# A change to a kernel

A Trainium2 kernel in raw Bass. Each change is traced through the code before it is run; then its result is given, and at the end why.

## The inputs

From the reference program:

~~~python
D_MODEL = 2048
BATCH = 1
SEQ = 512
DEPTH = 2
D_MIX = D_MODEL
N_GROUPS = 4
GROUP_W = D_MIX // N_GROUPS
ROPE_THETA = 500000.0
NORM_EPS = 1e-6
Q_BLOCK = 128
RW_HEAD = 64
RW_HEADS = GROUP_W // RW_HEAD
RW_DECAY_LORA = 32
RW_A_LORA = 32
RW_V_LORA = 32
RW_GN_EPS = 64e-5
RW_COLS = 3 * GROUP_W + RW_DECAY_LORA + RW_A_LORA
ML_HEADS = 4
ML_HEAD = GROUP_W // ML_HEADS
ML_CONV = 4
ML_CHUNK = 64
ML_COLS = 4 * GROUP_W + 2 * ML_HEADS
MLA_HEADS = 4
MLA_V = GROUP_W // MLA_HEADS
MLA_NOPE = 128
MLA_ROPE = 64
MLA_QK = MLA_NOPE + MLA_ROPE
MLA_Q_LORA = 384
MLA_KV_LORA = 256
MLA_COLS = MLA_Q_LORA + MLA_KV_LORA + MLA_ROPE
DA_HEADS = 4
DA_V = GROUP_W // DA_HEADS
DA_QK = DA_V // 2
DA_ROT = DA_QK // 4
DA_COLS = 3 * GROUP_W
IN_WIDTHS = (D_MIX, RW_COLS, ML_COLS, MLA_COLS, DA_COLS)
N_IN = sum(IN_WIDTHS)
kernel_name = 'hybrid_rwkv7_mlstm_mla_diffattn_parallel_heads'
~~~

The reference program's inputs, by name, type and shape:

~~~text
x: float32 [1, 512, 2048]
norm_g: float32 [2, 2048]
w_in: float32 [2, 2048, 7944]
w_out: float32 [2, 2048, 2048]
branch_beta: float32 [2, 4]
rw_mu: float32 [2, 1600]
rw_w0: float32 [2, 512]
rw_w_up: float32 [2, 32, 512]
rw_a0: float32 [2, 512]
rw_a_up: float32 [2, 32, 512]
rw_v0: float32 [1, 512]
rw_v_dn: float32 [1, 512, 32]
rw_v_up: float32 [1, 32, 512]
rw_k_k: float32 [2, 512]
rw_k_a: float32 [2, 512]
rw_r_k: float32 [2, 8, 64]
rw_ln_w: float32 [2, 512]
rw_ln_b: float32 [2, 512]
ml_conv_w: float32 [2, 4, 1024]
ml_conv_b: float32 [2, 1024]
ml_i_b: float32 [2, 4]
ml_f_b: float32 [2, 4]
ml_norm_g: float32 [2, 512]
mla_q_norm_g: float32 [2, 384]
mla_kv_norm_g: float32 [2, 256]
mla_w_q_b: float32 [2, 384, 768]
mla_w_kv_b: float32 [2, 256, 1024]
mla_q_g: float32 [2, 192]
mla_k_g: float32 [2, 192]
da_q_g: float32 [2, 64]
da_k_g: float32 [2, 64]
da_lq1: float32 [2, 64]
da_lk1: float32 [2, 64]
da_lq2: float32 [2, 64]
da_lk2: float32 [2, 64]
da_sub_g: float32 [2, 128]
~~~

## The kernel

This version passes the check below. Parts that the changes do not touch are left out, as marked.

~~~python
from contextlib import ExitStack
import math
import numpy as np
import concourse.bass as bass
from concourse import mybir
BF16 = mybir.dt.bfloat16
F32 = mybir.dt.float32
F32R = mybir.dt.float32r
ALU = mybir.AluOpType
ACT = mybir.ActivationFunctionType
AX = mybir.AxisListType.X
P = 128
D, T, DEPTH = 2048, 512, 2
NT = T // P
KT = D // P
G = 512
# ... lines 17 to 49 left out
OUT_PARTS = ((0, EARLY_K), (EARLY_K, KT))
OUT = [(4 * q + c, c, k, k == k0, k == k1 - 1) for q, (k0, k1) in enumerate(OUT_PARTS) for c in range(4) for k in range(k0, k1)]
TAIL = 4 * (len(OUT_PARTS) - 1)
EARLY = sum(q < TAIL for q, *_ in OUT)
ALL_STEPS = STEPS + len(OUT)
HI_FIRST, HI_LAST = 2 * KT, STEPS + EARLY + 4
N_RAW, N_SPLIT = 6, 4
Y_LOADS = STEPS - KT + 3 + N_RAW + N_SPLIT
def tiles_of(g):
    return 3 if g == G_MISC else 4
# ... lines 60 to 74 stand in the diff
                  ("ml_norm_g", 4), ("mla_q_norm_g", 3), ("mla_kv_norm_g", 2), ("mla_q_g", 2),
                  ("mla_k_g", 2), ("da_q_g", 1), ("da_k_g", 1), ("da_sub_g", 1), ("norm_g", 16),
                  ("gate_bias", 1), ("lambdas", 4)):
    COLS[_name] = _at
    _at += _n
N_PAR = _at
CONST = {}
_at = 0
for _name, _n in (("ident", P), ("ones", P), ("bones", P), ("eps", 2),
# ... lines 84 to 96 left out
def constants():
# ... lines 98 to 101 left out
    put("ident", np.eye(P))
    put("ones", np.ones((P, P)))
    same = r // 64 == q // 64
# ... lines 105 to 151 left out
    def put(name, layer, values, at=0):
# ... lines 153 to 168 left out
        for at, name in ((0, "ml_i_b"), (32, "ml_f_b")):
# ... lines 170 to 174 left out
def planned():
# ... lines 176 to 184 left out
    for k in range(4, KT):
        place("begin", 0, k)
    place("to_misc", through=G_MISC)
    for name in ("la_first", "la_sums", "la_v"):
# ... lines 189 to 242 left out
def build(nc, a, out):
    with ExitStack() as ctx:
# ... lines 245 to 283 left out
        ps = ctx.enter_context(nc.psum_tensor("ps", [P, 4, 512], F32))
# ... lines 285 to 288 left out
        ident, ones, bones = const("ident"), const("ones"), const("bones")
# ... lines 290 to 315 left out
        with nc.Block() as block:
# ... lines 317 to 333 left out
            def _(dve):
# ... lines 335 to 341 left out
                nc.vector.tensor_copy(mask_ident, ident).then_inc(s_flags, 1)
# ... lines 343 to 346 left out
        rw_lora = rg(T + 1)
        rw_in = rg(2, T + 1)
        rw_v = rg(4, T + 1)
# ... lines 350 to 359 left out
        rw_abv = rg(NT, 2, P)
        rw_bnT, rw_ktT, rw_vT = rg(NT, P), rg(NT, P), rg(NT, P)
        rw_gb, rw_gk = rg(8, P), rg(8, P)
# ... lines 363 to 368 left out
        rw_xt, rw_x, rw_y, rw_pu = r2(8, 64), r2(8, 64), r2(8, 64), r2(8, P)
# ... lines 370 to 394 left out
        la_v = rg(NT, G)
# ... lines 396 to 418 left out
        da_o, da_osq, da_ors = da_rsk, rg(T), rg(T)
# ... lines 420 to 435 left out
        ml_s = rg(NT, T)
        ml_h, ml_den, ml_sq = rg(T), rg(T), rg(T)
# ... lines 438 to 486 left out
        s_rw_factors = sem("rw_factors")
        s_rw_turned = sem("rw_turned")
# ... lines 489 to 497 left out
        s_rw_x_ready = sem("rw_x_ready")
        s_rw_levelled = sem("rw_levelled")
        s_rw_level_masked = sem("rw_level_masked")
        s_rw_x_mm = sem("rw_x_mm")
        s_rw_xt_mm = sem("rw_xt_mm")
        s_rw_x_stepped = sem("rw_x_stepped")
        s_rw_xt_stepped = sem("rw_xt_stepped")
# ... lines 505 to 511 left out
        s_rw_carried = sem("rw_carried")
        s_rw_y_whole = sem("rw_y_whole")
        s_rw_mean = sem("rw_mean")
# ... lines 515 to 526 left out
        s_la_sums = sem("la_sums")
# ... lines 528 to 565 left out
        s_da_sums = sem("da_sums")
# ... lines 567 to 569 left out
        s_da_half = sem("da_half")
# ... lines 571 to 592 left out
        with nc.Fori(0, DEPTH) as layer:
            with nc.Block() as block:
# ... lines 595 to 636 left out
                def _(pe):
# ... lines 638 to 665 left out
                    def out_product(n, i, bank):
                        _, _, k, first, last_k = OUT[n - STEPS]
                        w1, w2 = w_hi[:, n % N_SPLIT, :], w_lo[:, n % N_SPLIT, :]
                        y1, y2 = h_hi[:, k, i * P:(i + 1) * P], h_lo[:, k, i * P:(i + 1) * P]
# ... lines 670 to 693 left out
                    def fill(name, h=0, j=0):
                        for n, m in PLAN[name, h, j]:
                            (project if n < STEPS else out_early)(n, m)
# ... lines 697 to 718 left out
                    for half in (slice(0, 64), slice(64, P)):
# ... lines 720 to 724 left out
                    fill("la_sums")
# ... lines 726 to 733 left out
                    fill("la_v")
                    pe.wait_ge(s_la_v_copied, NT)
                    def turn_probs(n, probs, pt, v, h, name):
                        for j in range(NT):
                            for i in range(j, NT):
                                last = turn(ps[:, j, i * P:(i + 1) * P], probs[:, i, j * P:(j + 1) * P], ident)
# ... lines 740 to 746 left out
                    for h in range(HEADS):
# ... lines 748 to 751 left out
                        own = slice(64 * (h % 2), 64 * (h % 2) + 64)
# ... lines 753 to 759 left out
                        fill("la_heads", h)
# ... lines 761 to 763 left out
                        for i in range(NT):
                            qs = slice(i * P, (i + 1) * P)
                            mm(ps[:, 3, i:i + 1], la_hsq[:, 0, qs], ones[:, 0:1], start=True, stop=False)
                            last = mm(ps[:, 3, i:i + 1], la_hsq[own, 1, qs], ones[own, 0:1], start=False, stop=True)
                        last.then_inc(s_la_sums, 1)
                        if h % 2 == 0:
                            for half in (slice(0, 64), slice(64, P)):
                                last = mm(ps[half, 1, :], rot_mla[half, :], la_qp[half, :], start=True, stop=True)
                            last.then_inc(s_la_turned_pe, 1)
                        fill("la_qk", h)
                        pe.wait_ge(s_la_scaled, h + 2)
                        for i in range(NT):
                            qs, ks = slice(i * P, (i + 1) * P), slice(0, (i + 1) * P)
                            mm(ps[:, i, ks], la_q[:, qs], la_k[:, ks], start=True, stop=False)
                            mm(ps[:, i, ks], la_qp[own, qs], la_kp[own, ks], start=False, stop=False)
                            mm(ps[:, i, qs], mask_ident, neg, start=False, stop=True).then_inc(s_scores_mm, 1)
                        fill("la_probs", h)
                        pe.wait_ge(s_probs_ready, h + 1)
                        turn_probs(h, la_p, la_pt, la_v, h, "la_turned")
                        if h == 0:
                            fill("to_z_la")
                        fill("la_gate", h)
                    fill("to_k")
                    fill("rw_first")
# ... lines 788 to 790 left out
                    for j in range(4):
                        last = mm(ps[64:96, 0, :], rw_vdn[:, j, :], rw_v[:, j, 1:T + 1], start=(j == 0), stop=(j == 3))
# ... lines 793 to 795 left out
                    for hp in range(4):
                        if hp:
                            pe.wait_ge(s_y_ready, 4 + hp)
                        cols = slice(hp * P, (hp + 1) * P)
                        mm(ps[:, 0, :], rw_wup[0:32, cols], rw_lora[0:32, 1:T + 1], start=True, stop=True)
                        mm(ps[:, 1, :], rw_wup[32:64, cols], rw_lora[32:64, 1:T + 1], start=True, stop=True)
                        mm(ps[:, 2, :], rw_vup[64:96, cols], rw_vd[64:96, :], start=True, stop=True
                           ).then_inc(s_rw_lora_mm, 1)
                        fill("rw_lora", hp)
                        pe.wait_ge(s_rw_kk_sq, hp + 1)
                        mm(ps[:, 3, :], bones, rw_sq, start=True, stop=True).then_inc(s_rw_kk_sum, 1)
                        fill("rw_factors", hp)
                        pe.wait_ge(s_rw_factors, hp + 1)
                        for i in range(NT):
                            turn(ps[:, 0, i * P:(i + 1) * P], rw_ar[:, i, 0, :], ident)
                            turn(ps[:, 1, i * P:(i + 1) * P], rw_bn[:, i * P:(i + 1) * P], ident)
                            turn(ps[:, 2, i * P:(i + 1) * P], rw_kt[:, i * P:(i + 1) * P], ident)
                        mm(ps[:, 3, :], bones, rw_sq, start=True, stop=True).then_inc(s_rw_turned, 1)
                        fill("rw_turned", hp)
                        pe.wait_ge(s_rw_turned_copied, 3 * hp + 3)
                        for i in range(NT):
                            last = turn(ps[:, 0, i * P:(i + 1) * P], rw_v[:, hp, 1 + i * P:1 + (i + 1) * P], ident)
                        last.then_inc(s_rw_v_turned, 1)
                        fill("rw_v", hp)
                        pe.wait_ge(s_rw_v_copied, hp + 1)
                        halves = (slice(0, 64), slice(64, P))
                        for f, factor in enumerate((rw_beta, rw_kappa)):
                            if f:
                                pe.wait_ge(s_rw_bonus_ready, hp + 1)
                            for i in range(NT):
                                for c, chunk in enumerate(halves):
                                    for h, half in enumerate(halves):
                                        last = mm(ps[chunk, 2 * f + h, i * P:(i + 1) * P],
                                                  factor[half, i * P + 64 * c:i * P + 64 * c + 64],
                                                  rw_ar[half, i, :, chunk], start=True, stop=True)
# ... lines 831 to 841 stand in the diff
                            for i in range(NT):
                                for q in halves:
                                    last = mm(ps[q, 2 + h, i * 64:(i + 1) * 64], rw_gk[q, 4 * h + i, 0:64],
# ... lines 845 to 880 stand in the diff
                                              start=True, stop=True)
                            last.then_inc(s_rw_pu_mm, 1)
                        fill("rw_pu", hp)
                        pe.wait_ge(s_rw_pu_ready, 2 * hp + 2)
                        quarters = [(c, q, h, half) for c, q in enumerate(halves) for h, half in enumerate(halves)]
                        for i in range(NT):
                            own, fed = slice(i * 64, (i + 1) * 64), slice(256 + i * 64, 256 + (i + 1) * 64)
                            for c, q, h, half in quarters:
                                mm(ps[half, 2 + c, own], rw_pu[q, 4 * h + i, 0:64], rw_gb[q, 4 * h + i, 64:P],
                                   start=True, stop=True)
                            for c, q, h, half in quarters:
                                mm(ps[half, 2 + c, fed], rw_vT[q, i, half], rw_gk[q, 4 * h + i, 64:P],
                                   start=True, stop=False)
                            for c, q, h, half in quarters:
                                mm(ps[half, 2 + c, fed], rw_pu[q, 4 * h + i, 64:P], rw_gb[q, 4 * h + i, 64:P],
                                   start=False, stop=True)
                        for i in range(NT):
# ... lines 898 to 900 left out
                            for c, q, h, half in quarters:
                                mm(ps[half, c, i * P + 64:(i + 1) * P], rw_ktT[q, i, half], rw_vT[q, i, half],
# ... lines 903 to 909 left out
                        for c in range(1, NCH - 1):
                            if c > 1:
                                pe.wait_ge(s_rw_state_ready, (NCH - 2) * hp + c - 1)
                            for h in range(2):
                                half = slice(64 * h, 64 * h + 64)
# ... lines 915 to 920 left out
                        for c in range(NCH):
                            for h in range(2):
                                half = slice(64 * h, 64 * h + 64)
# ... lines 924 to 927 left out
                        fill("rw_carried", hp)
                        pe.wait_ge(s_rw_y_whole, hp + 1)
                        mm(ps[:, 0, :], bones, rw_yl, start=True, stop=True).then_inc(s_rw_mean, 1)
                        fill("rw_mean", hp)
# ... lines 932 to 935 left out
                        fill("rw_gate", hp)
                    fill("to_mlo")
                    fill("ml_first")
# ... lines 939 to 945 left out
                    for h in range(HEADS):
# ... lines 947 to 951 left out
                        fill("ml_qk", h)
# ... lines 953 to 958 left out
                        fill("ml_s", h)
# ... lines 960 to 962 left out
                        for i in range(NT):
                            mm(ps[:, 0, i * P:T], ml_v[:, i, h * P:(h + 1) * P], ml_s[:, i, i * P:T],
                               start=(i == 0), stop=(i == NT - 1))
                        for i in range(NT):
                            last = mm(ps[:, 1, i * P:T], ones, ml_s[:, i, i * P:T],
# ... lines 968 to 971 left out
                        fill("ml_h", h)
                        pe.wait_ge(s_ml_h_sq, h + 1)
                        mm(ps[:, 2, :], ones, ml_sq, start=True, stop=True).then_inc(s_ml_h_sum, 1)
                        fill("ml_gate", h)
# ... lines 976 to 978 left out
                    fill("da_first")
                    for h in range(HEADS):
# ... lines 981 to 991 left out
                        fill("da_sums", h)
# ... lines 993 to 1014 left out
                        mm(ps[:, 1, :], ones, da_osq, start=True, stop=True).then_inc(s_da_osum_mm, 1)
# ... lines 1016 to 1028 left out
                def _(act):
                    counts = [0]
                    def link(ins):
                        counts[0] += 1
                        ins.then_inc(s_act_order, 1)
                        act.wait_ge(s_act_order, counts[0])
                    def evacuate(g, m):
# ... lines 1036 to 1039 left out
                        if g == G_DAV:
                            nc.scalar.activation(da_v[:, m, :], ps_proj[:, m, :], ACT.Copy).then_inc(s_proj_copied, 1)
# ... lines 1042 to 1045 left out
                        nc.scalar.activation(stage[0:rows, m, :], ps_proj[0:rows, m, :], ACT.Copy).then_inc(s_proj_copied, 1)
# ... lines 1047 to 1054 left out
                    def fill(name, h=0, j=0):
                        for n, m in PLAN[name, h, j]:
                            if n < STEPS and n % KT == KT - 1:
                                evacuate(n // KT, m)
                            if m == tiles_of(n // KT if n < STEPS else 0) - 1 and n + N_SPLIT < HI_FIRST:
                                high_part(n + N_SPLIT)
# ... lines 1061 to 1084 left out
                    nc.scalar.activation(rs_b, ps_proj[:, 0, :], ACT.Copy).then_inc(s_rs_ready, 1)
                    for k in range(KT):
                        act.wait_ge(s_h_scaled, k + 1)
                        nc.scalar.activation(h_hi[:, k, :], h_whole[:, k % 4, :], ACT.Copy).then_inc(s_h_hi_ready, 1)
                        if k < N_SPLIT:
                            high_part(k)
                        if k > 3:
                            fill("begin", 0, k)
# ... lines 1093 to 1104 left out
                    fill("la_first")
# ... lines 1106 to 1111 left out
                    fill("la_sums")
                    for i in range(NT):
                        act.wait_ge(s_la_v_mm, i + 1)
                        nc.scalar.activation(la_v[:, i, :], ps[:, i, :], ACT.Copy).then_inc(s_la_v_copied, 1)
                    fill("la_v")
                    def copy_turned(n, pt, name):
                        act.wait_ge(s_probs_turned, n + 1)
                        for j in range(NT):
                            nc.scalar.activation(pt[:, j, j * P:T], ps[:, j, j * P:T], ACT.Copy).then_inc(s_probs_t_copied, 1)
                        fill(name, n % HEADS)
                    for h in range(HEADS):
# ... lines 1123 to 1127 left out
                        link(nc.scalar.activation(la_q, ps[:, 0, :], ACT.Copy, scale=col("mla_q_g")))
                        if h % 2 == 0:
                            link(nc.scalar.activation(la_qp, ps[:, 1, :], ACT.Copy, scale=col("mla_q_g", 1)))
                        nc.scalar.activation(la_k, ps[:, 2, :], ACT.Copy, scale=col("mla_k_g")).then_inc(s_la_heads_copied, 1)
                        fill("la_heads", h)
# ... lines 1133 to 1136 left out
                        fill("la_qk", h)
# ... lines 1138 to 1140 left out
                        fill("la_probs", h)
                        if h:
                            tanh_z(h, la_z, la_e)
                        copy_turned(h, la_pt, "la_turned")
# ... lines 1145 to 1150 left out
                        fill("la_gate", h)
# ... lines 1152 to 1164 left out
                    act.dma_start(rw_lora[0:64, 1:T + 1], p_dram[KPE_LORA, 64:P]).then_inc(s_rw_first_loaded, 16)
                    act.dma_start(rw_v[:, 0:2, 1:T + 1], p_dram[4 * G_V:4 * G_V + 2].rearrange("j p t -> p j t")).then_inc(s_rw_first_loaded, 16)
                    act.dma_start(rw_v[:, 2:4, 1:T + 1], p_dram[4 * G_V + 2:4 * G_V + 4].rearrange("j p t -> p j t")).then_inc(s_rw_first_loaded, 16)
# ... lines 1168 to 1171 left out
                    fill("rw_first")
                    act.wait_ge(s_rw_shifted, 1)
                    nc.scalar.activation(rw_lora[0:32, 1:T + 1], rw_lora[0:32, 1:T + 1], ACT.Tanh).then_inc(s_rw_lora_tanh, 1)
                    for hp in range(4):
# ... lines 1176 to 1179 left out
                        fill("rw_lora", hp)
# ... lines 1181 to 1188 left out
                        fill("rw_factors", hp)
# ... lines 1190 to 1192 left out
                            act.dma_start(rw_in[:, 1, 1:T + 1], p_dram[4 * G_K + hp + 1]).then_inc(s_rw_rk_loaded, 16)
                        nc.scalar.activation(rw_abv[:, :, :, 0:64], ps[:, 0, :].rearrange("p (i h k) -> p i h k", i=NT, h=2), ACT.Copy).then_inc(s_rw_turned_copied, 1)
                        nc.scalar.activation(rw_bnT, ps[:, 1, :].rearrange("p (i c) -> p i c", i=NT), ACT.Copy).then_inc(s_rw_turned_copied, 1)
                        nc.scalar.activation(rw_ktT, ps[:, 2, :].rearrange("p (i c) -> p i c", i=NT), ACT.Copy).then_inc(s_rw_turned_copied, 1)
                        fill("rw_turned", hp)
                        act.wait_ge(s_rw_v_turned, hp + 1)
                        nc.scalar.activation(rw_vT, ps[:, 0, :].rearrange("p (i c) -> p i c", i=NT), ACT.Copy).then_inc(s_rw_v_copied, 1)
                        fill("rw_v", hp)
                        fill("rw_gram", hp)
# ... lines 1202 to 1207 stand in the diff
                        fill("rw_x", hp)
                        for lv in range(len(LEVELS)):
                            fill("rw_level", hp, lv)
                        fill("rw_levels", hp)
                        for h in range(2):
                            act.wait_ge(s_rw_pu_mm, 2 * hp + h + 1)
                            nc.scalar.activation(rw_pu[:, 4 * h:4 * h + 4, :], ps[:, h, :].rearrange("p (i c) -> p i c", i=NT), ACT.Copy).then_inc(s_rw_pu_ready, 1)
                        fill("rw_pu", hp)
                        act.wait_ge(s_rw_local, hp + 1)
                        for q in range(2):
                            nc.scalar.activation(rw_st[:, 1 + q:NCH + 1:2, :], ps[:, q, :].rearrange("p (i s c) -> p i s c", i=NT, s=2)[:, :, 1, :], ACT.Copy).then_inc(s_rw_h_copied, 1)
                        fill("rw_local", hp)
# ... lines 1220 to 1222 left out
                        fill("rw_carried", hp)
                        fill("rw_mean", hp)
# ... lines 1225 to 1230 left out
                        fill("rw_gate", hp)
# ... lines 1232 to 1252 left out
                    for h in range(HEADS):
                        if h == 0:
                            fill("ml_first")
# ... lines 1256 to 1266 left out
                        fill("ml_qk", h)
# ... lines 1268 to 1271 left out
                        fill("ml_s", h)
# ... lines 1273 to 1277 left out
                        fill("ml_h", h)
                        act.wait_ge(s_ml_h_sum, h + 1)
                        rstd(ml_rs, ps[:, 2, :], P, EPS).then_inc(s_ml_h_rs, 1)
                        fill("ml_gate", h)
# ... lines 1282 to 1286 left out
                    def square_qk(h):
                        act.wait_ge(s_da_loaded, 32 * (h + 1))
                        link(nc.scalar.activation(da_sq, da_in, ACT.Square))
                        link(nc.scalar.activation(da_g[:, 0, :], da_in[:, 0, :], ACT.Copy, scale=col("da_q_g")))
                        nc.scalar.activation(da_g[:, 1, :], da_in[:, 1, :], ACT.Copy, scale=col("da_k_g")).then_inc(s_da_squared, 1)
# ... lines 1292 to 1304 left out
                    fill("da_first")
                    for h in range(HEADS):
# ... lines 1307 to 1310 left out
                        if h == 0:
                            fill("da_sums", h)
                        for half in range(2):
                            if half and h == 0:
                                fill("da_scores", h)
# ... lines 1316 to 1319 left out
                        if h == 0:
                            fill("da_half", h)
# ... lines 1322 to 1327 left out
                        nc.scalar.activation(da_osq, ps[:, 0, :], ACT.Square).then_inc(s_da_osq_ready, 1)
# ... lines 1329 to 1353 left out
                def _(dve):
                    counts = [0]
                    v = nc.vector
                    def link(ins):
                        counts[0] += 1
                        ins.then_inc(s_dve_order, 1)
                        dve.wait_ge(s_dve_order, counts[0])
                    MUL, ADD, SUB, MAX, MIN = ALU.mult, ALU.add, ALU.subtract, ALU.max, ALU.min
                    def gate(n, j, z, e, yo, y):
# ... lines 1363 to 1371 left out
                        if n < EARLY_K:
                            link(v.tensor_copy(e.bitcast(F32R), yo))
                            v.tensor_tensor(yo.bitcast(F32R), yo, e, SUB).then_inc(s_y_halves, 1)
# ... lines 1375 to 1386 left out
                    v.tensor_tensor(rs_diag, ident[:, None, :].to_broadcast([P, NT, P]), rs_x[:, :, None].to_broadcast([P, NT, P]), MUL).then_inc(s_rs_diag, 1)
# ... lines 1388 to 1394 left out
                    for k in range(KT):
# ... lines 1396 to 1398 left out
                        v.tensor_tensor(h_lo[:, k, :], h_whole[:, k % 4, :], h_hi[:, k, :].bitcast(F32), SUB).then_inc(s_h_split, 1)
# ... lines 1400 to 1411 left out
                    link(v.tensor_tensor(neg_lam, lam2[:, 1:2], lam2[:, 0:1], SUB))
                    link(v.tensor_tensor(neg_lam, neg_lam, lam_init, SUB))
# ... lines 1414 to 1417 left out
                    for h in range(HEADS):
                        own = slice(64 * (h % 2), 64 * (h % 2) + 64)
# ... lines 1420 to 1423 left out
                        link(v.tensor_tensor(la_kp[own, :], la_per[own, :], la_rsk[own, :], MUL))
# ... lines 1425 to 1434 left out
                        for i in range(NT):
                            ins = v.tensor_scalar(la_p[:, i, 0:(i + 1) * P], la_p[:, i, 0:(i + 1) * P], la_sum[:, i:i + 1], None, MUL)
                            if i == NT - 1:
                                ins.then_inc(s_probs_ready, 1)
                            else:
                                link(ins)
                        dve.wait_ge(s_pv_done, h + 1)
                        gate(h, 2, la_z, la_e, la_yo, ps[:, 0, :])
                    def shift(x, mu, rows_=slice(0, P)):
                        link(v.tensor_tensor(rw_d[rows_, :], x[rows_, 0:T], x[rows_, 1:T + 1], SUB))
# ... lines 1445 to 1448 left out
                    link(v.memset(rw_lora[0:64, 0:1], 0.0))
                    link(v.memset(rw_in[:, :, 0:1], 0.0))
                    link(v.memset(rw_v[:, :, 0:1], 0.0))
                    dve.wait_ge(s_rw_first_loaded, 16 * 8)
                    shift(rw_lora, col("rw_mu", 12), slice(0, 64)).then_inc(s_rw_shifted, 1)
                    dve.wait_ge(s_rw_shifted, 1)
                    for j in range(4):
                        ins = shift(rw_v[:, j, :], col("rw_mu", 8 + j))
                        if j < 3:
                            link(ins)
                    ins.then_inc(s_rw_v_shifted, 1)
                    dve.wait_ge(s_rw_vdn_mm, 1)
                    v.tensor_copy(rw_vd[64:96, :], ps[64:96, 0, :]).then_inc(s_rw_vd_ready, 1)
                    for hp in range(4):
                        r, k, vv = rw_in[:, 0, 1:T + 1], rw_in[:, 1, 1:T + 1], rw_v[:, hp, 1:T + 1]
                        dve.wait_ge(s_rw_rk_loaded, 32 * (hp + 1))
                        for x, mu in ((rw_in[:, 0, :], col("rw_mu", hp)), (rw_in[:, 1, :], col("rw_mu", 4 + hp))):
                            link(v.tensor_tensor(rw_kf, x[:, 0:T], x[:, 1:T + 1], SUB))
# ... lines 1467 to 1473 left out
                        v.tensor_tensor(rw_cm, rw_c, decay, SUB).then_inc(s_rw_decay, 1)
                        dve.wait_ge(s_rw_decay, hp + 1)
                        link(v.tensor_tensor(decay, v_first[:, hp, :], vv, SUB))
# ... lines 1477 to 1500 left out
                        by_chunk_rows = "p (i c) -> p i c"
                        for f, (dst, mask) in enumerate(((rw_gb, mask_b), (rw_gk, mask_k))):
                            dve.wait_ge(s_rw_gram, 2 * hp + f + 1)
                            for h in range(2):
                                ins = v.tensor_tensor(dst[:, 4 * h:4 * h + 4, :], ps[:, 2 * f + h, :].rearrange(by_chunk_rows, i=NT), mask[:, None, :].to_broadcast([P, NT, P]), MUL)
                                if f and h:
                                    ins.then_inc(s_rw_gram_masked, 1)
                                else:
                                    link(ins)
                            if f == 0:
                                link(v.tensor_tensor(rw_xt, rw_gb[:, :, 0:64], level1[:, None, :].to_broadcast([P, 8, 64]), MUL))
                                v.tensor_tensor(rw_xt, eye64[:, None, :].to_broadcast([P, 8, 64]), rw_xt, SUB).then_inc(s_rw_xt_first, 1)
# ... lines 1513 to 1528 stand in the diff
                        link(v.tensor_copy(rw_yl.rearrange("p (i c t) -> p c i t", i=NT, c=2), ps[:, 2:4, 256:512].rearrange("p c (i t) -> p c i t", i=NT)))
                        link(v.tensor_tensor(rw_wli, eye64[:, None, :].to_broadcast([P, NCH, 64]), last_w, MUL))
                        dve.wait_ge(s_rw_h_copied, 2 * hp + 2)
                        for q in range(2):
                            link(v.tensor_tensor(rw_gt[:, q:NCH:2, :], rw_wli[:, q:NCH:2, :], ps[:, q, :].rearrange("p (i s c) -> p i s c", i=NT, s=2)[:, :, 0, :], ADD))
                        v.memset(rw_st[:, 0, :], 0.0).then_inc(s_rw_local_ready, 1)
                        for c in range(1, NCH - 1):
                            dve.wait_ge(s_rw_state_mm, (NCH - 2) * hp + c)
                            for h in range(2):
                                half = slice(64 * h, 64 * h + 64)
                                ins = v.tensor_tensor(rw_st[half, c + 1, :], rw_st[half, c + 1, :], ps[half, h, c * 64:(c + 1) * 64], ADD)
                                if h:
                                    ins.then_inc(s_rw_state_ready, 1)
                                else:
                                    link(ins)
                        dve.wait_ge(s_rw_carried, hp + 1)
                        for h in range(2):
                            half = slice(64 * h, 64 * h + 64)
                            ins = v.tensor_tensor(rw_yl[half, :], rw_yl[half, :], ps[half, 2 + h, :], ADD)
                            if h:
                                ins.then_inc(s_rw_y_whole, 1)
                            else:
                                link(ins)
# ... lines 1552 to 1559 left out
                        gates, forget = slice(0, 36), slice(32, 36)
# ... lines 1561 to 1565 left out
                        if hp == 1:
                            dve.wait_ge(s_ml_gate_log, 1)
                            link(v.scalar_tensor_tensor(out=ml_sg[forget, :], in0=ml_gt[forget, :], scalar=0.0, in1=ml_sg[forget, :], op0=MIN, op1=SUB))
# ... lines 1569 to 1573 left out
                    def convolve(h):
                        dve.wait_ge(s_ml_qk_loaded, 32 * (h + 1))
                        for s, n in ((0, h), (1, 4 + h)):
                            link(v.tensor_scalar(ml_acc[:, s, :], ml_in[:, s, 3:T + 3], col("ml_conv_w", 24 + n), col("ml_conv_b", n), MUL, ADD))
                            for tap in (2, 1, 0):
                                ins = v.scalar_tensor_tensor(out=ml_acc[:, s, :], in0=ml_in[:, s, tap:tap + T], scalar=col("ml_conv_w", 8 * tap + n), in1=ml_acc[:, s, :], op0=MUL, op1=ADD)
                                if s and not tap:
                                    ins.then_inc(s_ml_conv, 1)
                                else:
                                    link(ins)
                    convolve(0)
                    for h in range(HEADS):
                        dve.wait_ge(s_ml_u_mm, h + 1)
                        link(v.tensor_tensor_scan(ml_m, carry, ps[:, 0, :], 0.0, MUL, MAX))
                        link(v.scalar_tensor_tensor(out=ml_nf, in0=ps[:, 1, :], scalar=-1.0, in1=ml_m, op0=MUL, op1=SUB))
                        for i in range(NT):
                            ins = v.tensor_scalar(ml_w[:, i, i * P:T], ml_m[:, i * P:T], ml_ucol[:, i, h:h + 1], 0.0, SUB, MAX)
                            if i == NT - 1:
                                ins.then_inc(s_ml_max, 1)
                            else:
                                link(ins)
# ... lines 1595 to 1598 left out
                        for i in range(NT):
                            link(v.scalar_tensor_tensor(out=ml_s[:, i, i * P:T], in0=ps[:, i, i * P:T], scalar=0.25 * float(P) ** -0.5, in1=ml_w[:, i, i * P:T], op0=MUL, op1=MUL))
                            ins = v.tensor_tensor(ml_s[:, i, i * P:(i + 1) * P], ml_s[:, i, i * P:(i + 1) * P], causal, MUL)
                            if i == NT - 1:
                                ins.then_inc(s_ml_s_ready, 1)
                            else:
                                link(ins)
# ... lines 1606 to 1611 left out
                        link(v.tensor_tensor(ml_h, ps[:, 0, :], ml_den, MUL))
                        v.tensor_tensor(ml_sq, ml_h, ml_h, MUL).then_inc(s_ml_h_sq, 1)
                        dve.wait_ge(s_ml_o_tanh, h + 1)
                        dve.wait_ge(s_ml_h_rs, h + 1)
                        link(v.scalar_tensor_tensor(out=ml_h, in0=ml_h, scalar=half_ml_g[:, h:h + 1], in1=ml_rs, op0=MUL, op1=MUL))
                        link(v.scalar_tensor_tensor(out=ml_h, in0=ml_oe, scalar=1.0, in1=ml_h, op0=ADD, op1=MUL))
                        gate(8 + h, 1, ml_z, ml_e, ml_yo, ml_h)
                    def split_y(k, y):
                        link(v.tensor_copy(h_hi[:, k, :], y))
                        v.tensor_tensor(h_lo[:, k, :], y, h_hi[:, k, :].bitcast(F32), SUB).then_inc(s_y_split, 1)
# ... lines 1622 to 1628 left out
                    def fill(name, h=0, j=0):
                        for n, i in PLAN[name, h, j]:
                            if n >= STEPS:
                                q, _, _, _, last_k = OUT[n - STEPS]
                                if last_k:
                                    if q == 0 and i == 0:
                                        dve.wait_ge(s_x_prefetched, 16)
                                    add_tile(q, i, ps_proj)
                    dve.wait_ge(s_da_first_loaded, 16)
                    for h in range(HEADS):
# ... lines 1639 to 1647 left out
                        for f in range(2):
# ... lines 1649 to 1655 left out
                            for i in (2 * f, 2 * f + 1):
                                b, ks = 2 * (i % 2), slice(0, (i + 1) * P)
                                link(v.tensor_scalar(da_a[:, i, ks], da_p[:, b, ks], da_sum[:, b:b + 1], None, MUL))
                                ins = v.scalar_tensor_tensor(out=da_a[:, i, ks], in0=da_p[:, b + 1, ks], scalar=da_sum[:, b + 1:b + 2], in1=da_a[:, i, ks], op0=MUL, op1=ADD)
                                if i % 2:
                                    ins.then_inc(s_da_half, 1)
# ... lines 1662 to 1698 left out
~~~

## The check

Each version is built for the chip and then run in the instruction-level simulator with its race detector on. The run must end, and the outputs must be finite and agree with the reference within bounds. A version can fail by a data race, a semaphore race, a deadlock, NaN or inf, wrong values, a read of memory that it has not written, or a refusal by the build. The simulator fills memory that was never written with NaN and refuses most reads of bytes that still belong to an earlier tile.

## Change 1, to the kernel above

~~~diff
--- before.py
+++ after.py
@@ -60,15 +60,15 @@
 PROJ_TILES = [(n, m) for n in range(STEPS) for m in range(tiles_of(n // KT))]
 OUT_TILES = [(n, m) for n in range(STEPS, STEPS + EARLY) for m in range(4)]
 FILL = dict(
-    begin=4, la_first=36, la_sums=17, la_v=4, la_heads=(7, 7, 7, 7), la_qk=(11, 10, 11, 10),
-    la_probs=(12, 12, 13, 10), la_turned=(3, 3, 3, 3), la_gate=(4, 4, 4, 4),
-    rw_first=8, rw_lora=(10, 9, 9, 9), rw_factors=(30, 36, 36, 31), rw_turned=(4, 4, 4, 4), rw_v=(2, 2, 2, 2),
+    begin=4, la_first=36, la_sums=18, la_v=4, la_heads=(7, 7, 7, 7), la_qk=(12, 11, 12, 11),
+    la_probs=(13, 13, 13, 13), la_turned=(3, 3, 3, 3), la_gate=(4, 4, 4, 4),
+    rw_first=8, rw_lora=(10, 9, 9, 9), rw_factors=(31, 36, 36, 32), rw_turned=(4, 4, 4, 4), rw_v=(2, 2, 2, 2),
     rw_gram=(4, 4, 4, 4), rw_x=(2, 2, 2, 2), rw_level=(1, 1, 1, 1), rw_levels=(1, 1, 1, 1),
     rw_pu=(1, 1, 1, 1), rw_local=(5, 5, 5, 5), rw_state=(1, 1, 1, 1), rw_state_last=(1, 1, 1, 1),
-    rw_carried=(2, 2, 2, 2), rw_mean=(3, 3, 3, 3), rw_gate=(12, 14, 14, 12),
-    ml_first=28, ml_qk=(17, 10, 10, 10), ml_s=(8, 7, 6, 6), ml_h=(14, 14, 12, 11), ml_gate=(11, 12, 12, 12),
-    da_first=8, da_sums=(15, 8, 8, 8), da_scores=(6, 5, 5, 5), da_half=(13, 14, 17, 17), da_turned=(3, 3, 3, 3),
-    da_osq=(2, 4, 2, 2), da_gate=(8, 8, 8, 8))
+    rw_carried=(2, 2, 2, 2), rw_mean=(3, 3, 3, 3), rw_gate=(13, 14, 13, 12),
+    ml_first=27, ml_qk=(17, 10, 10, 10), ml_s=(8, 7, 7, 6), ml_h=(14, 14, 12, 11), ml_gate=(12, 12, 12, 12),
+    da_first=17, da_sums=(16, 10, 10, 10), da_scores=(8, 6, 6, 6), da_half=(13, 15, 18, 18), da_turned=(3, 3, 3, 3),
+    da_osq=(3, 4, 3, 3), da_gate=(9, 10, 10, 10))
 COLS, _at = {}, 0
 for _name, _n in (("rw_mu", 13), ("rw_w0", 4), ("rw_a0", 4), ("rw_v0", 4), ("rw_k_k", 4), ("rw_k_a", 4),
                   ("rw_r_k", 4), ("rw_ln_w", 4), ("rw_ln_b", 4), ("ml_conv_w", 32), ("ml_conv_b", 8),
@@ -831,11 +831,15 @@
                             last.then_inc(s_rw_gram, 1)
                         fill("rw_gram", hp)
                         pe.wait_ge(s_rw_xt_first, hp + 1)
-                        for h in range(2):
-                            for i in range(NT):
-                                for q in halves:
-                                    last = mm(ps[q, h, i * 64:(i + 1) * 64], rw_xt[q, 4 * h + i, :], ident[q, q],
-                                              start=True, stop=True)
+                        swapped = ((halves[0], halves[1]), (halves[1], halves[0]))
+                        for i in range(NT):
+                            for q in halves:
+                                mm(ps[q, 0, i * 64:(i + 1) * 64], rw_xt[q, i, :], ident[q, q], start=True, stop=True)
+                        for i in range(NT):
+                            for q, o in swapped:
+                                mm(ps[q, 1, i * 64:(i + 1) * 64], rw_xt[q, 4 + i, :], ident[q, q], start=True, stop=True)
+                                last = mm(ps[o, 0, 256 + i * 64:256 + (i + 1) * 64], ident[q, q], rw_xt[q, 4 + i, :],
+                                          start=True, stop=True)
                         last.then_inc(s_rw_xt_turned, 1)
                         pe.wait_ge(s_rw_gram_masked, hp + 1)
                         for h in range(2):
@@ -845,36 +849,48 @@
                                               rw_vT[q, i, 64 * h:64 * h + 64], start=True, stop=True)
                         last.then_inc(s_rw_x_first, 1)
                         fill("rw_x", hp)
-                        pe.wait_ge(s_rw_x_ready, 4 * hp + 4)
+                        pe.wait_ge(s_rw_x_ready, 5 * hp + 5)
                         n_levels = len(LEVELS)
                         for lv in range(n_levels):
-                            for h in range(2):
-                                if lv:
-                                    pe.wait_ge(s_rw_x_stepped, 2 * ((n_levels - 1) * hp + lv - 1) + h + 1)
+                            if lv:
+                                pe.wait_ge(s_rw_x_stepped, (n_levels - 1) * hp + lv)
+                            for i in range(NT):
+                                own = slice(i * 64, (i + 1) * 64)
+                                for q, o in swapped:
+                                    mm(ps[q, 0, own], rw_gb[q, i, 0:64], rw_x[q, i, :], start=True, stop=True)
+                                    last = mm(ps[o, 2, own], rw_gb[q, 4 + i, 0:64], rw_x[q, 4 + i, :],
+                                              start=True, stop=True)
+                            last.then_inc(s_rw_levelled, 1)
+                            fill("rw_level", hp, lv)
+                            pe.wait_ge(s_rw_level_masked, n_levels * hp + lv + 1)
+                            if lv:
+                                pe.wait_ge(s_rw_xt_stepped, n_levels * hp + lv)
+                            if lv < n_levels - 1:
                                 for i in range(NT):
-                                    for q in halves:
-                                        last = mm(ps[q, 2 * h, i * 64:(i + 1) * 64], rw_gb[q, 4 * h + i, 0:64],
-                                                  rw_x[q, 4 * h + i, :], start=True, stop=True)
-                                last.then_inc(s_rw_levelled, 1)
-                            fill("rw_level", hp, lv)
-                            for h in range(2):
-                                pe.wait_ge(s_rw_level_masked, 2 * (n_levels * hp + lv) + h + 1)
-                                if lv:
-                                    pe.wait_ge(s_rw_xt_stepped, 2 * (n_levels * hp + lv - 1) + h + 1)
-                                if lv < n_levels - 1:
-                                    for i in range(NT):
+                                    fed = slice(256 + i * 64, 256 + (i + 1) * 64)
+                                    for q, o in swapped:
+                                        mm(ps[q, 0, fed], rw_xt[q, i, :], rw_y[q, i, :], start=True, stop=True)
+                                        last = mm(ps[o, 2, fed], rw_xt[q, 4 + i, :], rw_y[q, 4 + i, :],
+                                                  start=True, stop=True)
+                                last.then_inc(s_rw_x_mm, 1)
+                                for i in range(NT):
+                                    own = slice(i * 64, (i + 1) * 64)
+                                    for h in range(2):
                                         for q in halves:
-                                            last = mm(ps[q, 2 * h, 256 + i * 64:256 + (i + 1) * 64], rw_xt[q, 4 * h + i, :],
-                                                      rw_y[q, 4 * h + i, :], start=True, stop=True)
-                                    last.then_inc(s_rw_x_mm, 1)
+                                            last = mm(ps[q, 2 * h + 1, own], rw_y[q, 4 * h + i, :], rw_xt[q, 4 * h + i, :],
+                                                      start=True, stop=True)
+                            else:
                                 for i in range(NT):
-                                    for q in halves:
-                                        last = mm(ps[q, 2 * h + 1, i * 64:(i + 1) * 64], rw_y[q, 4 * h + i, :],
-                                                  rw_xt[q, 4 * h + i, :], start=True, stop=True)
-                                last.then_inc(s_rw_xt_mm, 1)
+                                    own = slice(i * 64, (i + 1) * 64)
+                                    for q, o in swapped:
+                                        mm(ps[q, 1, own], rw_y[q, i, :], rw_xt[q, i, :], start=True, stop=True)
+                                        mm(ps[o, 3, own], ident[q, q], rw_xt[q, 4 + i, :], start=True, stop=False)
+                                        last = mm(ps[o, 3, own], rw_y[q, 4 + i, :], rw_xt[q, 4 + i, :],
+                                                  start=False, stop=True)
+                            last.then_inc(s_rw_xt_mm, 1)
                         fill("rw_levels", hp)
                         for h in range(2):
-                            pe.wait_ge(s_rw_xt_stepped, 2 * (n_levels * hp + n_levels - 1) + h + 1)
+                            pe.wait_ge(s_rw_xt_stepped, n_levels * (hp + 1))
                             for i in range(NT):
                                 for q in halves:
                                     last = mm(ps[q, h, i * P:(i + 1) * P], rw_xt[q, 4 * h + i, :], rw_abv[q, i, h, :],
@@ -1202,6 +1218,7 @@
                         act.wait_ge(s_rw_xt_turned, hp + 1)
                         for h in range(2):
                             nc.scalar.activation(rw_x[:, 4 * h:4 * h + 4, :], ps[:, h, 0:256].rearrange("p (i c) -> p i c", i=NT), ACT.Copy).then_inc(s_rw_x_ready, 1)
+                        nc.scalar.activation(rw_xt[:, 4:8, :], ps[:, 0, 256:512].rearrange("p (i c) -> p i c", i=NT), ACT.Copy).then_inc(s_rw_x_ready, 1)
                         act.wait_ge(s_rw_x_first, hp + 1)
                         for h in range(2):
                             nc.scalar.activation(rw_abv[:, :, h, 64:P], ps[:, 2 + h, 0:256].rearrange("p (i c) -> p i c", i=NT), ACT.Copy).then_inc(s_rw_x_ready, 1)
@@ -1513,16 +1530,27 @@
                         n_levels = len(LEVELS)
                         for lv in range(n_levels):
                             level_mask = levels[:, lv * 64:(lv + 1) * 64][:, None, :].to_broadcast([P, NT, 64])
-                            for h in range(2):
-                                dve.wait_ge(s_rw_levelled, 2 * (n_levels * hp + lv) + h + 1)
-                                v.tensor_tensor(rw_y[:, 4 * h:4 * h + 4, :], ps[:, 2 * h, 0:256].rearrange(by_chunk_rows, i=NT), level_mask, MUL).then_inc(s_rw_level_masked, 1)
-                            for h in range(2):
-                                j = slice(4 * h, 4 * h + 4)
-                                if lv < n_levels - 1:
-                                    dve.wait_ge(s_rw_x_mm, 2 * ((n_levels - 1) * hp + lv) + h + 1)
-                                    v.tensor_tensor(rw_x[:, j, :], rw_x[:, j, :], ps[:, 2 * h, 256:512].rearrange(by_chunk_rows, i=NT), SUB).then_inc(s_rw_x_stepped, 1)
-                                dve.wait_ge(s_rw_xt_mm, 2 * (n_levels * hp + lv) + h + 1)
-                                v.tensor_tensor(rw_xt[:, j, :], rw_xt[:, j, :], ps[:, 2 * h + 1, 0:256].rearrange(by_chunk_rows, i=NT), SUB).then_inc(s_rw_xt_stepped, 1)
+                            y0, y1 = rw_y[:, 0:4, :], rw_y[:, 4:8, :]
+                            m0, m1 = (ps[:, b, 0:256].rearrange(by_chunk_rows, i=NT) for b in (0, 2))
+                            dve.wait_ge(s_rw_levelled, n_levels * hp + lv + 1)
+                            link(v.tensor_tensor(y0, m0, level_mask, MUL))
+                            v.scalar_tensor_tensor(out=y1, in0=m1, scalar=1.0 if lv < n_levels - 1 else -1.0, in1=level_mask, op0=MUL, op1=MUL).then_inc(s_rw_level_masked, 1)
+                            if lv < n_levels - 1:
+                                dve.wait_ge(s_rw_x_mm, (n_levels - 1) * hp + lv + 1)
+                                for h in range(2):
+                                    j = slice(4 * h, 4 * h + 4)
+                                    ins = v.tensor_tensor(rw_x[:, j, :], rw_x[:, j, :], ps[:, 2 * h, 256:512].rearrange(by_chunk_rows, i=NT), SUB)
+                                    if h:
+                                        ins.then_inc(s_rw_x_stepped, 1)
+                                    else:
+                                        link(ins)
+                            dve.wait_ge(s_rw_xt_mm, n_levels * hp + lv + 1)
+                            t0, t1 = (ps[:, b, 0:256].rearrange(by_chunk_rows, i=NT) for b in (1, 3))
+                            link(v.tensor_tensor(rw_xt[:, 0:4, :], rw_xt[:, 0:4, :], t0, SUB))
+                            if lv < n_levels - 1:
+                                v.tensor_tensor(rw_xt[:, 4:8, :], rw_xt[:, 4:8, :], t1, SUB).then_inc(s_rw_xt_stepped, 1)
+                            else:
+                                v.tensor_copy(rw_xt[:, 4:8, :], t1).then_inc(s_rw_xt_stepped, 1)
                         dve.wait_ge(s_rw_local, hp + 1)
                         chunks_ar = rw_ar[:, :, 1, :].rearrange("p i (c t) -> p c i t", c=2)
                         link(v.tensor_tensor(chunks_ar, chunks_ar, ps[:, 2:4, 0:256].rearrange("p c (i t) -> p c i t", i=NT), ADD))
~~~

### Trace

1. Hunks in order.
- FILL: counts of projection/output steps per PE slot change; PLAN is derived from them.
- PE turn: head 0 of `rw_xt` is turned into bank 0. Head 1 is turned into bank 1, plus an unturned copy into `ps[o, 0, 256:512]` on the opposite partitions.
- PE levels: one increment per level on `s_rw_levelled` and `s_rw_xt_mm`, and one on `s_rw_x_mm` at each level but the last; head 1's bank 2 outputs go to `ps[o, 2, ...]`. The last level writes `ps[o, 3, own]` from two matmuls. Waits are renumbered.
- ACT: a fifth `s_rw_x_ready` increment, copying bank 0 columns 256:512 to `rw_xt[:, 4:8, :]`.
- DVE: one mask increment per level, y1 by `scalar_tensor_tensor`, one `s_rw_x_stepped` at each level but the last and one `s_rw_xt_stepped` per level, and `tensor_copy` at the last level.

2. FILL totals. la_sums +1, la_qk +4, la_probs +5, rw_factors +2, rw_gate 0, ml_first -1, ml_s +1, ml_gate +1, da_first +9, da_sums +7, da_scores +5, da_half +3, da_osq +3, da_gate +7: 47 more slots. The consumer `planned()` and the output waits are mostly left out, so whether surplus slots are dropped cannot be read. PE, ACT and DVE all walk the same PLAN. ACT calls `fill("da_sums", h)`, `da_scores` and `da_half` only for h == 0; larger early counts move projection work earlier, away from the skipped slots. No printed line shows a break.

3. Does the head 1 data end in the right place? For q = 0:64, o = 64:128, the turn matmul `ident[q, q]`, `rw_xt[q, 4 + i, :]` gives identity times XT of chunk q, on partitions o. `ident[64:128, 64:128]` is also an identity. After ACT's copy, `rw_xt[o, 4+i]` holds chunk q's XT. `ps[q, 1, own]` gives X of chunk q unswapped, and goes to `rw_x[:, 4:8]`.

4. Level 0, head 1. `ps[o, 2, own]` = gb(chunk q)ᵀ times x(chunk q), so `rw_y[o, 4+i]` is chunk q's Y. Then `mm(ps[o, 2, fed], rw_xt[q, 4 + i, :], rw_y[q, 4 + i, :])` reads chunk o's XT and Y on partitions q and writes chunk o's result on o. `rw_x[o]` holds chunk o, so the subtraction matches. The XT matmul `ps[q, 3, own]` stays swapped, matching swapped `rw_xt`. A middle level repeats this.

5. Last level, head 1. y1 is multiplied by -1.0. `ident` times `rw_xt[q, 4+i]` starts the group, and -Yᵀ times XT is added: XT - YᵀXT of chunk o, placed on partitions o, unswapped. DVE copies it instead of subtracting. `rw_pu` then reads `rw_xt[q, 4 * h + i, :]` beside `rw_abv[q, i, h, :]`, both unswapped. Head 0's y0 has no sign change and still subtracts. The algebra agrees.

6. Does the level mask differ between halves? It is now applied to chunk q's Y on partitions o. The construction of `levels` is left out. Before, the same column slice served two chunks undergoing the same 64-row inversion, which needs the same pattern in both halves. The printed `same = r // 64 == q // 64` and `eye64` point to 64-periodic constants. No printed contradiction.

7. Accumulation bits. The Trainium skill's PSUM page says `first_mm` clears bits of the whole bank on the written quadrants, not data. In bank 3 partitions o, the pair (start=True, then start=False) has no other write to that bank and those quadrants between. Iteration q=64:128 writes quadrants 0 and 1. Each group closes before the next i clears. Every other new matmul is a single-step group, including `ps[o, 0, 256:...]`, so earlier columns keep their values.

8. Semaphore counts; call the level count n. `s_rw_x_ready`: ACT gives 2 + 1 + 2 = 5, PE waits 5, 10, 15, 20. `s_rw_levelled`: DVE waits n*hp+lv+1, one increment each. `s_rw_level_masked`: only y1 increments, and y0 is linked before it. `s_rw_x_mm`: n-1 per hp, wait (n-1)*hp+lv+1. `s_rw_x_stepped`: PE at lv waits (n-1)*hp+lv, the number finished after lv-1; the h=0 subtraction is linked. `s_rw_xt_stepped`: PE waits n*hp+lv, then n*(hp+1). `s_rw_xt_mm` increments on both branches: n per hp. No wait lies beyond its producer. Per-layer clearing is left out, but values are derived the same way from hp in each layer.

9. ACT's write of `rw_xt[:, 4:8]`. Its earlier readers, the turn matmuls, are covered by `act.wait_ge(s_rw_xt_turned, hp + 1)`; DVE's first write came before `s_rw_xt_first`, which PE awaited. The next PE reader waits for x_ready 5*hp+5. DVE reads it after `s_rw_xt_mm`, which follows that wait. Both directions are ordered.

10. PSUM between engines. The turn writes all of bank 0 while DVE masks banks 2 and 3; DVE's bank 0/1 reads are linked before `s_rw_xt_first`. x_first writes banks 2/3 after `s_rw_gram_masked`, while ACT reads 0/1. Level lv: DVE reads 0/2 for x while PE writes 1/3; at lv+1 PE writes 0/2 only after x_stepped, while DVE may read 1/3. PE rewrites 1/3 after `s_rw_xt_stepped`. For `rw_pu`, banks 0/1 are free: m0 was read before level_masked, t0 before the last xt_stepped.

11. SBUF reuse. DVE rewrites `rw_y` at lv+1 after having waited for `s_rw_xt_mm` of lv, the last reader. Its `rw_xt` write also follows x_mm, since the TensorE page says matmuls complete in program order. DVE re-reads its own `rw_x` through `s_rw_x_mm`, which PE issues after x_stepped.

12. Row tiles. The PSUM page warns of two TensorE writes from different row tiles into one bank × quadrant at the same time. Within levels, bank 0 quadrants q always come from rows q and bank 2 quadrants o from rows q. In the turn there is a seam: loop one ends with rows 64:128 writing bank 0 partitions 64:128, and two matmuls later rows 0:64 write bank 0 partitions 64:128, columns 256:320. Only the bank 1 matmul stands between. That one needs the array tile used just before the rows 64:128 write, so the overlap is narrow; no semaphore excludes it. Bytes are disjoint and both are TensorE writes in queue order. This remains open as a hardware hazard.

13. Operand legality. The STT takes one PSUM input and one SBUF mask, shapes [P, 4, 64]. `tensor_copy` from bank 3 to SBUF is legal. Crossing rows q to columns o is already used by the `quarters` matmuls. Each output is 64 columns inside one bank, and 256 + 4*64 = 512 fits.

14. Weighing. No certain fault follows from the printed lines. The riskiest new access is ACT's overwrite of `rw_xt[:, 4:8]`, closed by `pe.wait_ge(s_rw_x_ready, 5 * hp + 5)`. The remaining risks are the bank 0 row-tile seam and the unseen planner. A pass is the forecast.

Verdict before the run: it passes the check (chance of passing: 71 in 100).

### Result

The version failed with a data race.

~~~text
PsumBankConflict: PSUM bank conflict (core 0): PE WRITE(ps) and the earlier PE WRITE(ps) both use PSUM bank 4, partitions 64-95, and nothing orders them: the earlier instruction is PE instruction #1581 and engine PE is only synchronized with PE instructions through #1545. PSUM collision: two Tensor Engine matmuls from different row tiles (stationary operands at SBUF partitions 64 and 0, tiling mode 64x64) write the same PSUM bank quadrant (partitions 64-127 and 64-127) without ordering. The PE array runs different row tiles of one tiling mode concurrently; on trn2 this is NRT error 1004 (PSUM_COLLISION) at 4 or more fp32 columns per matmul and silently wrong sums at 1-2 columns.
Prior Instruction I-5565 :  PE Matmult out=[dt.float32@ps_set+131264:[[2048, 64], [1, 64]]] in=[dt.float32@always_set+24768:[[386, 64], [1, 64]], dt.float32@arena_set+1575303:[[24528, 64], [1, 64]]] start_tensor_calc=True stop_tensor_calc=True tile_size=(64, 64) tile_position=(64, 64) 
Current Instruction I-5567 :  PE Matmult out=[dt.float32@ps_set+131328:[[2048, 64], [1, 64]]] in=[dt.float32@arena_set+5575:[[24528, 64], [1, 64]], dt.float32@always_set:[[386, 64], [1, 64]]] start_tensor_calc=True stop_tensor_calc=True tile_size=(64, 64) tile_position=(0, 64) 
~~~

## Trying a fix

Step 12 found it. #1581 is loop one's last turn, rows 64:128 into columns 192:256 of `ps` bank 0, partitions 64:128; I-5567 is the first swapped copy, `ps[o, 0, 256:320]`, from rows 0:64. A cross-engine wait must separate them; `s_rw_x_ready` at `5 * hp + 2` supplies it.

~~~diff
--- before.py
+++ after.py
@@ -838,6 +838,5 @@
                         for i in range(NT):
                             for q, o in swapped:
-                                mm(ps[q, 1, i * 64:(i + 1) * 64], rw_xt[q, 4 + i, :], ident[q, q], start=True, stop=True)
-                                last = mm(ps[o, 0, 256 + i * 64:256 + (i + 1) * 64], ident[q, q], rw_xt[q, 4 + i, :],
+                                last = mm(ps[q, 1, i * 64:(i + 1) * 64], rw_xt[q, 4 + i, :], ident[q, q],
                                           start=True, stop=True)
                         last.then_inc(s_rw_xt_turned, 1)
@@ -848,4 +847,9 @@
                                     last = mm(ps[q, 2 + h, i * 64:(i + 1) * 64], rw_gk[q, 4 * h + i, 0:64],
                                               rw_vT[q, i, 64 * h:64 * h + 64], start=True, stop=True)
+                        pe.wait_ge(s_rw_x_ready, 5 * hp + 2)
+                        for i in range(NT):
+                            for q, o in swapped:
+                                last = mm(ps[o, 0, 256 + i * 64:256 + (i + 1) * 64], ident[q, q], rw_xt[q, 4 + i, :],
+                                          start=True, stop=True)
                         last.then_inc(s_rw_x_first, 1)
                         fill("rw_x", hp)
@@ -1219,6 +1223,6 @@
                         for h in range(2):
                             nc.scalar.activation(rw_x[:, 4 * h:4 * h + 4, :], ps[:, h, 0:256].rearrange("p (i c) -> p i c", i=NT), ACT.Copy).then_inc(s_rw_x_ready, 1)
+                        act.wait_ge(s_rw_x_first, hp + 1)
                         nc.scalar.activation(rw_xt[:, 4:8, :], ps[:, 0, 256:512].rearrange("p (i c) -> p i c", i=NT), ACT.Copy).then_inc(s_rw_x_ready, 1)
-                        act.wait_ge(s_rw_x_first, hp + 1)
                         for h in range(2):
                             nc.scalar.activation(rw_abv[:, :, h, 64:P], ps[:, 2 + h, 0:256].rearrange("p (i c) -> p i c", i=NT), ACT.Copy).then_inc(s_rw_x_ready, 1)
~~~

ACT raises `s_rw_x_ready` to `5 * hp + 2` only after `s_rw_xt_turned` and its two `rw_x` copies, so the swapped writes follow the turns and ACT's reads of bank 0. ACT's third increment waits for `s_rw_x_first`, which now follows the swapped writes; the total stays five and no cycle arises. Levels still wait for all five. The unseen planner with the new FILL counts remains the main risk, and a pass is likely. Chance of passing: 84 in 100.

The patched version passed the check.

The run confirms that `pe.wait_ge(s_rw_x_ready, 5 * hp + 2)` closes the collision and that the new FILL counts pass; the patched version was not run on a chip. The patch cures the fault, the mirrored pair included. It gives up an overlap: the swapped copies wait for ACT, and `s_rw_x_first` rises after them. "A cross-engine wait must separate them" is false: a bank whose quadrants have no other row tile in flight would also do.

## Why change 1 failed

The rule is in the PSUM page and the message: different row tiles of one tiling mode may not write one bank × quadrant at the same time, even at disjoint columns, and queue order does not separate them. The old turn kept rows q on partitions q, so each quadrant had one row tile. A chip can be harmed when the two overlap in time: the page measured error 1004 at 4 or more fp32 columns, and these have 64.

The trace in hindsight. Step 12 found exactly this pair, saw that "no semaphore excludes it", and then left it as "a hardware hazard". It let the bank 1 matmul between them, disjoint bytes and queue order count for something. That matmul uses rows 0:64 and array columns 0:64, so it waits for nothing on the rows 64:128 tile. The page it cited demands synchronisation by bank × quadrant, and the check fails a version on any data race, so the finding should have been the verdict.

The step also missed the mirror case: head 0's rows 0:64 write to bank 0 partitions 0:64, followed by the copy from rows 64:128. The message names only the other pair; in the patched version the same wait orders it. Step 10 compared engines only and did not pair PE with PE. Step 14 called ACT's overwrite, which is ordered, the riskiest access and left the seam as a remaining risk. The sum of 47 in step 2 and the semaphore counts in step 8 recount correctly.

To carry over. When a change alters the rows that matmuls read or the partitions or bank that they write, list for each PSUM bank × quadrant the row tiles that write it. Two writes from different row tiles of one tiling mode to one bank × quadrant can collide, whatever the columns, unless there is an explicit drain of PE in between or PE waits in between for something that follows the completion of the first.
